# A change to a kernel

A Trainium2 kernel in Tile. Each change is traced through the code before it is run; then its result is given, and at the end why.

## The inputs

From the reference program:

~~~python
D_MODEL = 2048
BATCH = 1
SEQ = 256
DEPTH = 1
N_MEM = 256
N_MIXERS = 2
EXPAND = 2
INNER = EXPAND * D_MODEL
XA_HEADS = 4
XA_WIDTH = INNER // 4
XA_DIM = XA_WIDTH // XA_HEADS
MIX_WIDTH = INNER - XA_WIDTH
DN_HEAD_DIM = 128
DN_V_HEADS = MIX_WIDTH // DN_HEAD_DIM
DN_QK_HEADS = DN_V_HEADS // 2
DN_QK_WIDTH = DN_QK_HEADS * DN_HEAD_DIM
DN_CONV = 4
DN_CHUNK = 64
DN_MIX_COLS = 2 * DN_QK_WIDTH + MIX_WIDTH + 2 * DN_V_HEADS
DN_PROJ = DN_MIX_COLS + XA_WIDTH + INNER
SB_HEAD_DIM = 128
SB_HEADS = MIX_WIDTH // SB_HEAD_DIM
SB_BLOCK = 128
SB_MIX_COLS = 3 * MIX_WIDTH
SB_PROJ = SB_MIX_COLS + XA_WIDTH + INNER
EPS = 1e-6
kernel_name = "hybrid_deltanet_stickbreaking_memxattn"
_drawn_inputs = setup_inputs
def setup_inputs(seed: int = 0) -> dict:
    key = jax.random.key(seed)
    ks = jax.random.split(key, 20)
    f32 = jnp.float32
    n_dn = (DEPTH + N_MIXERS - 1) // N_MIXERS
    n_sb = DEPTH // N_MIXERS
    def dense(k, shape, fan_in):
        return jax.random.normal(k, shape, f32) * fan_in ** -0.5
    def gain(k, shape):
        return 1.0 + 0.02 * jax.random.normal(k, shape, f32)
    dt = jnp.exp(jax.random.uniform(ks[10], (n_dn, DN_V_HEADS), f32,
                                    minval=math.log(1e-3), maxval=math.log(1e-1)))
    return {
        "x": jax.random.normal(ks[0], (BATCH, SEQ, D_MODEL), f32),
        "mem": jax.random.normal(ks[1], (BATCH, N_MEM, D_MODEL), f32),
        "norm_g": gain(ks[2], (DEPTH, D_MODEL)),
        "mem_norm_g": gain(ks[3], (D_MODEL,)),
        "mem_w_kv": dense(ks[4], (DEPTH, D_MODEL, 2 * XA_WIDTH), D_MODEL),
        "xa_q_norm_g": gain(ks[5], (DEPTH, XA_DIM)),
        "xa_k_norm_g": gain(ks[6], (DEPTH, XA_DIM)),
        "w_out": dense(ks[7], (DEPTH, INNER, D_MODEL), INNER),
        "dn_w_in": dense(ks[8], (n_dn, D_MODEL, DN_PROJ), D_MODEL),
        "dn_conv_w": dense(ks[9], (n_dn, DN_CONV, 2 * DN_QK_WIDTH + MIX_WIDTH), DN_CONV),
        "dn_a_log": jnp.log(jax.random.uniform(ks[11], (n_dn, DN_V_HEADS), f32, minval=1.0, maxval=16.0)),
        "dn_dt_bias": dt + jnp.log(-jnp.expm1(-dt)),
        "dn_out_norm_g": gain(ks[12], (n_dn, DN_HEAD_DIM)),
        "sb_w_in": dense(ks[13], (n_sb, D_MODEL, SB_PROJ), D_MODEL),
        "sb_q_norm_g": gain(ks[14], (n_sb, SB_HEAD_DIM)),
        "sb_k_norm_g": gain(ks[15], (n_sb, SB_HEAD_DIM)),
    }
def setup_inputs(seed=0):
    import zlib
    import numpy as np
    out = dict(_drawn_inputs(seed))
    spreads = {}
    factors = {'norm_g': 3.636,
     'mem_norm_g': 8.0,
     'xa_q_norm_g': 8.0,
     'xa_k_norm_g': 8.0,
     'dn_out_norm_g': 6.763}
    for name, (base, spread) in spreads.items():
        noise = np.random.default_rng([zlib.crc32(name.encode()), seed]).standard_normal(out[name].shape)
        drawn = base * np.exp(spread * noise) if base else spread * noise
        out[name] = __import__('jax').numpy.asarray(drawn.astype(out[name].dtype))
    for name, factor in factors.items():
        out[name] = (out[name] * factor).astype(out[name].dtype)
    return out
~~~

## The kernel

This version passes the check below. Parts that the changes do not touch are left out, as marked.

~~~python
import heapq
from contextlib import ExitStack
import concourse.bass as bass
import concourse.tile as tile
from concourse import mybir
from concourse._compat import with_exitstack
F32 = mybir.dt.float32
F32R = mybir.dt.float32r
AF = mybir.ActivationFunctionType
ALU = mybir.AluOpType
AX = mybir.AxisListType
PSUM = bass.MemoryType.PSUM
DRAM = bass.MemoryType.DRAM
D_MODEL = 2048
SEQ = 256
N_MEM = 256
NKT = D_MODEL // 128
NPAIR = 12
NB = 2
C = 128
EPS = 1e-6
P_NG, P_MG, P_GQ, P_GK, P_GO, P_AL, P_DT, P_CW = 0, 16, 32, 34, 36, 37, 38, 40
N_PRM = P_CW + 48 * 4
K_ID, K_MU, K_ONE = 0, 128, 256
N_CST = 257
LOOK = 2
WARM = 7
XPACE = 3.0
HOP = 0.25
PINNED = 45.0
SLACK = 0.7
POLL = 0.3
CALM = 1.6
INV_CALM = 1.2
GATE_CALM = 1.6
LATE_DECAY = ("q", 3)
SPLIT = ("q", 9)
PLAN = [("V", 0), ("V", 1)] * 6 + [("V", 0)] * 2 + [("V", 1)] * 2
PLAN += [("K", 0)] * 8 + [("K", 1)] * 8 + [("ab", 0)]
def _tiles(*ts):
    for t in ts:
        PLAN.extend([t, t])
for _t in range(8):
    _tiles(("x", _t))
for _t in range(6):
    _tiles(("k", _t))
    PLAN.extend([("Z", 6 + _t // 3)] * (3, 3, 2, 4, 4, 0)[_t])
for _t in range(3):
    PLAN.extend([("Z", _t)] * 8)
for _t in range(NPAIR):
    _tiles(("q", _t), ("v", 2 * _t), ("v", 2 * _t + 1))
    if _t < 2:
# ... lines 53 to 57 left out
STREAM = [_k for _k in PLAN if _k[0] != "Z"] + [("z", _t) for _t in range(32) for _ in range(2)]
N_PLAIN = len(PLAN) - 64
@with_exitstack
def hybrid_kernel(ctx: ExitStack, tc: tile.TileContext, x, xT, memT, W, prm_d, cst_d, out):
    nc = tc.nc
    now, fin = [0.0], [0.0]
    def pin(ins):
        return tc.keep_in_program_order(ins) if PINNED is None or now[0] < PINNED else ins
    class Pinned:
        def __init__(self, eng):
            self.eng = eng
        def __getattr__(self, op):
            return lambda *a, **k: pin(getattr(self.eng, op)(*a, **k))
    te, sy = Pinned(nc.tensor), Pinned(nc.sync)
    class Engine:
        def __init__(self, eng, cost):
            self.eng, self.cost, self.end, self.table = eng, cost, 0.0, None
        def run(self, t, after=0.0):
            self.end = max(self.end, now[0], after) + t
            fin[0] = max(fin[0], self.end)
        def __getattr__(self, op):
            def call(*a, **k):
                self.run(self.cost(self, op, a, k))
                return pin(getattr(self.eng, op)(*a, **k))
            return call
    def width(ap):
        n = 1
        for d in ap.shape[1:]:
            n *= d
        return n
    def ve_cost(e, op, a, k):
        o_ = k.get("in_", k.get("out", a[0] if a else None))
        rate = 6.5 if op == "reciprocal" else 0.52 if op == "memset" else 1.04
        return 0.08 + width(o_) * rate / 1000.0 + 0.05 * (op == "scalar_tensor_tensor")
    def se_cost(e, op, a, k):
        t = 0.06 + width(a[0]) * 0.835 / 1000.0 + 0.1 * ("accum_out" in k)
        t += 0.09 * (not isinstance(k.get("scale", 1.0), float))
        if op == "activation" and a[2] in (AF.Exp, AF.Silu):
            t += 1.3 * (e.table != a[2])
            e.table = a[2]
        return t
    ve, se = Engine(nc.vector, ve_cost), Engine(nc.scalar, se_cost)
    po = Engine(nc.gpsimd, lambda e, op, a, k: 0.6)
    class Transfers:
        def dma_start(self, *a, **k):
            fin[0] = max(fin[0], now[0] + 3.0)
            return sy.dma_start(*a, **k)
    sd = Transfers()
    cp = ctx.enter_context(tc.tile_pool(name="cp", bufs=1))
    stp = ctx.enter_context(tc.tile_pool(name="stp", bufs=5))
    wp = ctx.enter_context(tc.tile_pool(name="wp", bufs=4))
    s2p = ctx.enter_context(tc.tile_pool(name="s2p", bufs=66))
    smp = ctx.enter_context(tc.tile_pool(name="smp", bufs=3))
    ps = ctx.enter_context(tc.tile_pool(name="ps", bufs=1, space=PSUM))
    dp = ctx.enter_context(tc.tile_pool(name="dp", bufs=1, space=DRAM))
    def S2(name, shape, dt=F32):
        return s2p.tile([128] + list(shape), dt, name=name, tag="s2")
    def SM(name, shape, bufs=3, dt=F32):
        n = 1
        for d in shape:
            n *= d
        if n > 128:
            return smp.tile([128] + list(shape), dt, name=name, tag="s1k", bufs=12)
        if n > 16:
            return smp.tile([128] + list(shape), dt, name=name, tag="s512", bufs=3)
        return smp.tile([128] + list(shape), dt, name=name, tag=name, bufs=bufs)
    PB = {"pa": 2, "m": 2, "tr": 1, "A": 2, "B": 1}
    idle = {tag: [0.0] * n for tag, n in PB.items()}
    held = {}
    def PS(tag, name):
        idle[tag].remove(min(idle[tag]))
        pt = ps.tile([128, 512], F32, name=name, tag=tag, bufs=PB[tag])
        held[id(pt)] = (tag, pt)
        return pt
    def spare(tag, n=1):
        return sum(t <= now[0] for t in idle[tag]) >= n
    def give(pt, t):
        idle[held.pop(id(pt))[0]].append(t)
    def bank(tag, name):
        yield from until(lambda: spare(tag))
        return PS(tag, name)
    heap = []
    nproc = [0]
    def mm(o_, lhsT, rhs, start, stop):
        n = width(rhs)
        if rhs.dtype == F32:
            now[0] += {32: 0.015, 64: 0.038}.get(rhs.shape[0], max(0.19, 4 * n / 2400.0))
        else:
            now[0] += max(0.092, n / 2400.0 + 0.017)
        te.matmul(o_, lhsT, rhs, start=start, stop=stop)
    def tr(o_, i_):
        now[0] += 0.093
        te.transpose(o_, i_, ident)
    def spawn(gen, delay=0.0):
        nproc[0] += 1
        heapq.heappush(heap, (now[0] + delay, nproc[0], gen))
    def step_side():
        while heap and heap[0][0] <= now[0]:
            _, _, g = heapq.heappop(heap)
            fin[0] = now[0]
            try:
                d = next(g)
                spawn(g, max(fin[0] - now[0], 0.0) + HOP if d is None else d)
            except StopIteration:
                pass
    def until(cond):
        while not cond():
            yield POLL
    def pe_soon():
        yield max(fin[0] - now[0], 0.0) + SLACK
    def hold(cond):
        t = now[0]
        while not cond():
            now[0] += 0.1
            step_side()
            assert now[0] < t + 60
    def calm(queued=CALM):
        while ve.end > now[0] + queued:
            yield ve.end - now[0] - queued
    cst = cp.tile([128, N_CST], F32, name="cst", tag="cst")
    prm = cp.tile([128, N_PRM], F32, name="prm", tag="prm")
    ident = cst[:, K_ID : K_ID + 128]
    ones = cst[:, K_ONE : K_ONE + 1]
    mhalf = cp.tile([128, 8], F32, name="mhalf", tag="mhalf")
    ve.memset(mhalf, -0.5)
    gqk = cp.tile([128, 2], F32, name="gqk", tag="gqk")
    warm = cp.tile([128, 512], mybir.dt.bfloat16, name="warm", tag="warm")
    ve.memset(warm, 0.0)
    wps = ps.tile([128, 512], F32, name="warm", tag="B", bufs=PB["B"])
    for _ in range(WARM):
        te.matmul(wps, warm[:, 0:128], warm, start=True, stop=True)
    now[0] = 4.0
    def rsqrt(o_, i_, n):
        po.tensor_tensor(out=o_, in0=i_, in1=mhalf[:, 0:n], op=ALU.pow)
    wpos, plain, zpos = [0], [0], {}
    ahead, raws = [], []
    free = [0.0] * 5
    dma = [0.0]
    def wraw():
        n = wpos[0]
        st = stp.tile([128, 1024], F32, name="st", tag="st")
        kind, t = PLAN[n]
        src, dst = st, st
        if kind == "Z":
            s4 = zpos.get(t, 0)
            zpos[t] = s4 + 1
            u = N_PLAIN + 8 * t
            data = W[u : u + 8].rearrange("(t f) p c -> f p t c", f=2)[s4 // 4][:, :, s4 % 4 * 256 : s4 % 4 * 256 + 256]
            src = st.rearrange("p (t k c) -> p k t c", t=4, k=2)
            dst = st.rearrange("p (t c) -> p t c", t=4)
        else:
            data = W[plain[0]]
            plain[0] += 1
            if kind == "ab":
                src = st.rearrange("p (k c) -> p k c", c=64)
        dma[0] = max(dma[0], free.pop(0)) + 1.46
        if n == 0:
            for a in range(2):
                w = slice(a * 512, (a + 1) * 512)
                sy.dma_start(dst[:, w], data[:, w])
        else:
            sy.dma_start(dst, data)
            if 2 * n < NKT:
                mem_load(2 * n)
        wpos[0] += 1
        raws.append((n, kind, st, src, dma[0] + 2.0))
    def first_loads():
        mst[0] = S2("mst", [512])
        for a in range(2):
            w = slice(a * 256, (a + 1) * 256)
            pin(nc.scalar.dma_start(mst[0][:, w], memT[0][:, w]))
            if a == 0:
                pin(nc.scalar.dma_start(prm[:, 0:P_CW], prm_d[:, 0:P_CW]))
    def wnext():
        while wpos[0] < len(PLAN) and free:
            wraw()
        n, kind, st, src, landed = raws.pop(0)
        wt = wp.tile([128, 2, 1024], F32R, name="wt", tag="wt")
        hi, lo = wt[:, 0, :], wt[:, 1, :]
        if kind == "Z":
            hi, lo = [h.rearrange("p (k t c) -> p k t c", k=2, t=4) for h in (hi, lo)]
        if kind == "ab":
            v = wt.rearrange("p a (k c) -> p (a k c)", c=64).rearrange("p (k a c) -> p k a c", a=2, c=64)
            hi, lo = v[:, :, 0, :], v[:, :, 1, :]
        parts = 2 if n == 0 else 1
        for a in range(parts):
            w = slice(a * 1024 // parts, (a + 1) * 1024 // parts)
            se.run(0.06 + 0.87 / parts, landed)
            pin(se.eng.copy(hi[:, w] if parts > 1 else hi, st[:, w] if parts > 1 else src))
            if parts > 1:
                mem_prep(a)
            ve.run(0.08 + 1.07 / parts, se.end)
            pin(ve.eng.tensor_tensor(out=lo[:, w] if parts > 1 else lo, in0=st[:, w] if parts > 1 else src,
                                 in1=hi[:, w] if parts > 1 else hi, op=ALU.subtract))
        free.append(ve.end)
        ahead.append((wt, ve.end))
    def wload():
        while (raws or wpos[0] < len(PLAN)) and len(ahead) <= LOOK:
            wnext()
        wt, t = ahead.pop(0)
        now[0] = max(now[0], t)
        return wt
    hs = [None] * NKT
    def proj_a(done, tag="pa"):
        hold(lambda: spare(tag))
        pt = PS(tag, "pa")
        for kt in range(NKT):
            if kt % 8 == 0:
                wt = wload()
            hold(lambda: hs[kt] is not None)
            c = slice(kt % 8 * 128, (kt % 8 + 1) * 128)
            mm(pt, wt[:, 0, c], hs[kt].rearrange("p a t -> p (a t)"), start=(kt == 0), stop=False)
            mm(pt[:, 256:512], wt[:, 1, c], hs[kt][:, 0, :], start=False, stop=(kt == NKT - 1))
            if kt == NKT - 1:
                done(pt)
            yield kt % 8 == 7
    def proj_ab(done):
        hold(lambda: spare("B"))
        pt = PS("B", "pab")
        wt = wload().rearrange("p a k -> p (a k)")
        for kt in range(NKT):
            hold(lambda: hs[kt] is not None)
            mm(pt, wt[:, kt * 128 : (kt + 1) * 128], hs[kt].rearrange("p a t -> p (a t)"), start=(kt == 0), stop=(kt == NKT - 1))
            if kt == NKT - 1:
                done(pt)
            yield kt == NKT - 1
    def halves(pt):
        raw = S2("raw", [2, 256])
        se.copy(raw.rearrange("p a t -> p (a t)"), pt)
        give(pt, se.end)
        yield
        ve.tensor_tensor(out=raw[:, 0, :], in0=raw[:, 0, :], in1=raw[:, 1, :], op=ALU.add)
        yield
        return raw[:, 0, :]
    def proj_b(steps, act, tag, done, before=None):
# ... lines 293 to 318 left out
    def mem_load(k0):
        mst[k0 // 2] = S2("mst", [512])
        dma[0] += 0.75
        sy.dma_start(mst[k0 // 2], memT[k0 // 4][:, k0 % 4 * 256 : k0 % 4 * 256 + 512])
# ... lines 323 to 336 left out
    def mem_piece(s):
        if not ahead:
            wnext()
            wnext()
        for kt in memq.pop(0) if memq else ():
            mem_prep(kt)
    def m_act(kt, r):
        return ms[kt][:, 0, r * 128 : (r + 1) * 128], ms[kt][:, 1, r * 128 : (r + 1) * 128]
    msq = []
    def mean_sq(sq, cols):
        pss = yield from bank("tr", "pss")
        for r in range(2):
            mm(pss[:, r : r + 1], sq[:, r * 128 : (r + 1) * 128], ones, start=True, stop=True)
        yield 0.2
        ve.tensor_scalar(out=cols, in0=pss[:, 0:2], scalar1=1.0 / D_MODEL, scalar2=EPS, op0=ALU.mult, op1=ALU.add)
        give(pss, ve.end)
    msm = cp.tile([128, 6], F32, name="msm", tag="msm")
    vm = [[None] * 2 for _ in range(2)]
    ready = set()
    def mem_stats():
        sy.dma_start(cst, cst_d)
        sy.dma_start(prm[:, P_CW:], prm_d[:, P_CW:])
        ve.tensor_tensor(out=gqk, in0=prm[:, P_GQ : P_GQ + 2], in1=prm[:, P_GK : P_GK + 2], op=ALU.mult)
        for a in range(1, 8):
            yield from until(lambda: len(msq) > a)
            yield
            ve.tensor_tensor(out=msq[0], in0=msq[0], in1=msq[a], op=ALU.add)
            yield from calm()
        ve.tensor_tensor(out=msq[0][:, 0:256], in0=msq[0][:, 0:256], in1=msq[0][:, 256:512], op=ALU.add)
        yield from pe_soon()
        yield from mean_sq(msq[0][:, 0:256], msm[:, 0:2])
        yield
        rsqrt(msm[:, 2:4], msm[:, 0:2], 2)
        ve.tensor_scalar(out=msm[:, 4:6], in0=msm[:, 0:2], scalar1=EPS, scalar2=None, op0=ALU.mult)
        ready.add("mem")
    def v_done(cb):
        def done(r, pt):
            def go():
                yield from until(lambda: "mem" in ready)
                vh, vl = S2("vmh", [512], F32R), S2("vml", [512], F32R)
                se.activation(vh, pt, AF.Copy, scale=msm[:, 2 + r : 3 + r])
                yield
                ve.scalar_tensor_tensor(out=vl, in0=pt, scalar=msm[:, 2 + r : 3 + r], in1=vh,
                                        op0=ALU.mult, op1=ALU.subtract)
                give(pt, ve.end)
                vm[r][cb] = (vh, vl)
            spawn(go())
        return done
    ssx = cp.tile([128, 4], F32, name="ssx", tag="ssx")
    def tok_prep():
        raw = []
        acc = S2("xacc", [512])
        for q in range(10):
            if q < 8:
                raw.append(S2("xraw", [512]))
                sy.dma_start(raw[q], xT[q // 2][:, q % 2 * 512 : q % 2 * 512 + 512])
            yield XPACE
            if q >= 2:
                sq = acc if q == 2 else S2("xsqk", [512])
                se.activation(sq, raw[q - 2], AF.Square)
                yield
                if q > 2:
                    ve.tensor_tensor(out=acc, in0=acc, in1=sq, op=ALU.add)
        ve.tensor_tensor(out=acc[:, 0:256], in0=acc[:, 0:256], in1=acc[:, 256:512], op=ALU.add)
        yield from pe_soon()
        yield from mean_sq(acc[:, 0:256], ssx[:, 2:4])
        yield
        rsqrt(ssx[:, 0:2], ssx[:, 2:4], 2)
        yield
        rbs = []
        for r in range(2):
            rb = SM("rbb", [128])
            ve.tensor_scalar(out=rb, in0=ident, scalar1=0.0, scalar2=ssx[:, r : r + 1], op0=ALU.mult, op1=ALU.add)
            rbs.append(rb)
        yield from pe_soon()
        rbp = yield from bank("m", "rbp")
        for r in range(2):
            mm(rbp[:, r * 128 : (r + 1) * 128], rbs[r], ident, start=True, stop=True)
        rbc = S2("rbc", [256])
        se.copy(rbc, rbp[:, 0:256])
        give(rbp, se.end)
        for q in range(8):
            new = []
            for k4 in range(2):
                kt = 2 * q + k4
                src = raw[q][:, k4 * 256 : (k4 + 1) * 256]
                hf = SM("hf", [256])
                ve.scalar_tensor_tensor(out=hf, in0=src, scalar=prm[:, P_NG + kt : P_NG + kt + 1], in1=rbc,
                                        op0=ALU.mult, op1=ALU.mult)
                new.append((kt, hf, S2("hkt", [2, 256], F32R)))
            yield
            for kt, hf, h in new:
                se.copy(h[:, 0, :], hf)
            yield
            for kt, hf, h in new:
                ve.tensor_tensor(out=h[:, 1, :], in0=hf, in1=h[:, 0, :], op=ALU.subtract)
                hs[kt] = h
    kT = [None] * 4
    def k_done(cb):
        ss = []
        kss = SM("kss", [12], 2)
        def done(r, pt):
            def go():
# ... lines 440 to 459 left out
                for r2 in range(2):
                    give(ss[r2], ve.end)
                yield from pe_soon()
                for hh in range(2):
                    sls = [kn[r2][:, hh * 256 : (hh + 1) * 256] for r2 in range(2)]
                    pk = yield from bank("m", "pk")
                    for r2 in range(2):
                        for dt in range(2):
                            tr(pk[:, dt * 256 + r2 * 128 : dt * 256 + (r2 + 1) * 128], sls[r2][:, dt * 128 : (dt + 1) * 128])
                    yield 0.3
                    kh, kl = S2("kTh", [2, 256], F32R), S2("kTl", [2, 256], F32R)
                    for dt in range(2):
                        se.activation(kh[:, dt, :], pk[:, dt * 256 : (dt + 1) * 256], AF.Copy, scale=gqk[:, dt : dt + 1])
                    yield
                    for dt in range(2):
                        ve.scalar_tensor_tensor(out=kl[:, dt, :], in0=pk[:, dt * 256 : (dt + 1) * 256],
                                                scalar=gqk[:, dt : dt + 1], in1=kh[:, dt, :],
                                                op0=ALU.mult, op1=ALU.subtract)
                    give(pk, ve.end)
                    yield
                    kT[2 * cb + hh] = (kh, kl)
            spawn(go())
        return done
    def small(name, shape):
        return cp.tile([128] + shape, F32, name=name, tag=name)
    gcc, bet = small("gcc", [NB, 24]), small("bet", [NB, 24])
    egc, ekd = small("egc", [24]), small("ekd", [24])
    dD, dT = [None] * NPAIR, [None] * NPAIR
    ra, rbeta = slice(0, 24), slice(32, 56)
    dgc = dp.tile([24, 256], F32, name="dgc", tag="dgc")
    dgl = dp.tile([1, 24], F32, name="dgl", tag="dgl")
    def gates(pt):
        abl = S2("abl", [256])
        yield 0.2
        ab = yield from halves(pt)
        se.copy(abl[0:64], ab[64:128])
        yield
        ve.tensor_tensor(out=ab[0:64], in0=ab[0:64], in1=abl[0:64], op=ALU.add)
        def G(name):
            return S2(name, [256])
        gx, gn, gu, gs, gp, gc2 = G("gx"), G("gn"), G("gu"), G("gs"), G("gp"), G("gc2")
        nA = SM("nA", [2], 1)
        yield
        ve.tensor_scalar(out=gx[ra], in0=ab[ra], scalar1=prm[ra, P_DT : P_DT + 1], scalar2=None, op0=ALU.add)
        ve.tensor_scalar(out=gn[rbeta], in0=ab[rbeta], scalar1=-1.0, scalar2=80.0, op0=ALU.mult, op1=ALU.min)
        ve.scalar_tensor_tensor(out=gn[ra], in0=gx[ra], scalar=-1.0, in1=gx[ra], op0=ALU.mult, op1=ALU.min)
        yield
        se.activation(nA[ra, 0:1], prm[ra, P_AL : P_AL + 1], AF.Exp)
        se.activation(gu[ra], gn[ra], AF.Exp)
        se.activation(gu[rbeta], gn[rbeta], AF.Exp)
        yield
        ve.tensor_scalar(out=nA[ra, 1:2], in0=nA[ra, 0:1], scalar1=-1.0, scalar2=None, op0=ALU.mult)
        ve.tensor_scalar(out=gs[ra], in0=gu[ra], scalar1=2.0, scalar2=None, op0=ALU.add)
        ve.tensor_scalar(out=gs[rbeta], in0=gu[rbeta], scalar1=1.0, scalar2=None, op0=ALU.add)
        ve.reciprocal(gn[ra], gs[ra])
        yield
        yield from calm(GATE_CALM)
        beta = G("beta")
        ve.reciprocal(beta[rbeta], gs[rbeta])
        yield
        yield from calm(GATE_CALM)
        ve.tensor_tensor(out=gs[ra], in0=gu[ra], in1=gn[ra], op=ALU.mult)
        ve.tensor_tensor(out=gn[ra], in0=gs[ra], in1=gs[ra], op=ALU.mult)
        ve.tensor_scalar(out=gp[ra], in0=gn[ra], scalar1=1.0 / 15, scalar2=None, op0=ALU.mult)
        for d in (13, 11, 9, 7, 5, 3):
            yield
            yield from calm(GATE_CALM)
            ve.scalar_tensor_tensor(out=gp[ra], in0=gp[ra], scalar=1.0 / d, in1=gn[ra], op0=ALU.add, op1=ALU.mult)
        ve.scalar_tensor_tensor(out=gp[ra], in0=gp[ra], scalar=1.0, in1=gs[ra], op0=ALU.add, op1=ALU.mult)
        yield
        yield from calm(GATE_CALM)
        ve.tensor_scalar(out=gx[ra], in0=gx[ra], scalar1=0.0, scalar2=None, op0=ALU.max)
        ve.scalar_tensor_tensor(out=gp[ra], in0=gp[ra], scalar=2.0, in1=gx[ra], op0=ALU.mult, op1=ALU.add)
        ve.tensor_scalar(out=gp[ra], in0=gp[ra], scalar1=nA[ra, 1:2], scalar2=None, op0=ALU.mult)
        cur, nxt = gp, gc2
        for s in (1, 2, 4, 8, 16, 32, 64):
            yield
            yield from calm(GATE_CALM)
            cv = cur[ra].rearrange("h (n c) -> h n c", n=NB)
            nv = nxt[ra].rearrange("h (n c) -> h n c", n=NB)
            ve.tensor_tensor(out=nv[:, :, s:C], in0=cv[:, :, s:C], in1=cv[:, :, 0 : C - s], op=ALU.add)
            ve.tensor_copy(nv[:, :, 0:s], cv[:, :, 0:s])
            cur, nxt = nxt, cur
        yield
        gcT = cur
        sd.dma_start(dgc, gcT[ra])
        sd.dma_start(dgl.rearrange("o h -> h o"), gcT[ra, C - 1 : C])
        yield
        glb = S2("glb", [24])
        sd.dma_start(glb, dgl.to_broadcast([128, 24]))
        yield from pe_soon()
        pc = []
        for _ in range(2):
            pc.append((yield from bank("m", "pc")))
        pcv = [t[:, 0:48].rearrange("p (n h) -> p n h", n=NB) for t in pc]
        for a, (src, rr) in enumerate(((gcT, ra), (beta, rbeta))):
            for b in range(NB):
                mm(pcv[a][:, b, :], src[rr, b * C : (b + 1) * C], cst[rr, K_ID + rr.start : K_ID + rr.stop],
# ... lines 558 to 573 left out
        def load(p):
            es[p] = S2("erow", [2, 256])
            sy.dma_start(es[p], dgc[2 * p : 2 * p + 2].unsqueeze(0).to_broadcast([128, 2, 256]))
# ... lines 577 to 599 left out
            def go():
                yield 0.2
                qh, ql, sq = xq[hd]
                qf = yield from halves(pt)
                se.copy(qh[:, dt, :], qf)
                se.activation(sq[:, dt, :], qf, AF.Square)
                yield
                ve.tensor_tensor(out=ql[:, dt, :], in0=qf, in1=qh[:, dt, :], op=ALU.subtract)
                if dt == 1:
                    yield from attend(hd, qh, ql, sq)
            spawn(go())
        return done
    def exact(o_, ahl, bhl, start, stop):
        mm(o_, ahl[0], bhl[0], start=start, stop=False)
        mm(o_, ahl[0], bhl[1], start=False, stop=False)
        mm(o_, ahl[1], bhl[0], start=False, stop=stop)
# ... lines 616 to 660 left out
        c0 = (hd % 2) * 256
# ... lines 662 to 676 left out
        se.activation(acc, raw, AF.Copy, scale=prm[:, w0 + 3 : w0 + 4])
# ... lines 678 to 685 left out
    KQ = [None] * NPAIR
    srk = small("srk", [NPAIR, NB])
    sN, sV, sR = small("sN", [NB, 24]), small("sV", [NB, 24]), small("sR", [24])
    N2 = [None] * NPAIR
    Y = [None] * NPAIR
    grams = set()
    def k_tile_done(p):
        def done(pt):
            KQ[p] = S2("kq", [2, 256])
            spawn(conv(pt, 12 + p, KQ[p][:, 0, :], f"k{p}"))
            spawn(gram(p), 1.0)
        return done
    def bh(t, p, b=None):
        return t[:, :, 2 * p : 2 * p + 2] if b is None else t[:, b, 2 * p : 2 * p + 2]
# ... lines 700 to 725 left out
        N2[p], dD[p] = d, None
# ... lines 727 to 729 left out
    dN = [dp.tile([24, 129 * C], F32, name=f"dN{g}", tag=f"dN{g}") for g in range(2)]
    dY = [dp.tile([96, 32, 32], F32, name=f"dY{g}", tag=f"dY{g}") for g in range(2)]
    dX = [dp.tile([96, 32, 32], F32, name=f"dX{g}", tag=f"dX{g}") for g in range(2)]
    def mat(t):
        return t[:, 0 : C * C].rearrange("s (r c) -> s r c", c=C)
    def diag(t):
        return (t.rearrange("s (k e) -> (s k) e", k=4)[:, 0 : 32 * C]
                .rearrange("p (r c) -> p r c", c=C)[:, :, 0:32])
    def inverse(g):
        yield from until(lambda: all(p in grams for p in range(6 * g, 6 * g + 6)))
        yield 0.5
        nn = [S2("inN", [16, 32])[0:96] for _ in range(2)]
        xt = [S2("inXT", [16, 32])[0:96] for _ in range(2)]
        for f in range(2):
            sd.dma_start(nn[f], diag(dN[g])[:, 16 * f : 16 * f + 16])
        for f in range(2):
            po.memset(xt[f], 0.0)
        yield
        for f in range(2):
            po.memset(xt[f].rearrange("s c r -> s (c r)")[:, 16 * f : 512 : 33], 1.0)
        yield
        for i in range(1, 32):
            yield from calm(INV_CALM)
            work = []
            for f in range(2):
                w, j0 = min(16, i - 16 * f), 16 * f
                if w > 0:
                    tm = S2("inT", [16 * 32])[0:96]
                    work.append((f, w, j0, tm[:, 0 : w * (i - j0)].rearrange("s (c j) -> s c j", c=w)))
            for f, w, j0, tv in work:
                ve.tensor_tensor(out=tv, in0=xt[f][:, 0:w, j0:i],
                                 in1=nn[i // 16][:, i % 16, j0:i].unsqueeze(1).to_broadcast([96, w, i - j0]), op=ALU.mult)
            for f, w, j0, tv in work:
                ve.tensor_reduce(out=xt[f][:, 0:w, i], in_=tv, axis=AX.X, op=ALU.add)
            if len(work) == 1:
                ve.run(0.25)
        yield
        xn = nn
        for f in range(2):
            for e in range(2):
                ve.tensor_copy(xn[e][:, :, 16 * f : 16 * f + 16], xt[f][:, :, 16 * e : 16 * e + 16].rearrange("s c r -> s r c"))
        yield
        for f in range(2):
            sd.dma_start(dY[g][:, 16 * f : 16 * f + 16], xt[f])
        for f in range(2):
            sd.dma_start(dX[g][:, 16 * f : 16 * f + 16], xn[f])
        yield
        nat = dX[g].rearrange("(s k) r c -> k r s c", k=4)
        tsp = dY[g].rearrange("(s k) r c -> k r s c", k=4)
        for q in range(3):
            xs = S2("XN", [8, 64])
            ys = [S2("Y", [4, C]) for _ in range(2)]
            for t in [xs] + ys:
                po.memset(t, 0.0)
            yield
            for e in range(2):
                for k, r0, c0 in ((0, 64 * e, 0), (1, 64 * e + 32, 32), (2, 96 - 64 * e, 0)):
                    sd.dma_start(xs[r0 : r0 + 32, 4 * e : 4 * e + 4, c0 : c0 + 32],
                                 nat[k][:, 8 * q + 4 * e : 8 * q + 4 * e + 4])
            for p2 in range(2):
                s0 = 8 * q + 4 * p2
                for k in range(4):
                    b = slice(32 * k, 32 * k + 32)
                    sd.dma_start(ys[p2][b, :, b], tsp[k][:, s0 : s0 + 4])
            yield
            yield from merge(6 * g + 2 * q, xs, ys)
    def merge(p0, xs, ys):
        n2 = [N2[p0 + e].rearrange("r b h c -> r (b h) c") for e in range(2)]
        ef = [(e, f) for e in range(2) for f in (0, 64)]
        def at(e, f):
            r = 64 * e if f == 0 else 96 - 64 * e
            return slice(r, r + 32)
        pm = yield from bank("m", "pm")
        a1, y12, x21 = [pm[:, w * 128 : w * 128 + 128].rearrange("r (s c) -> r s c", s=4) for w in range(3)]
        a = SM("Am", [4, 32])
        for s_ in range(4):
            for e, f in ef:
                mm(a1[at(e, f), s_, :], n2[e][f + 32 : f + 64, s_, f : f + 32], ys[e][f + 32 : f + 64, s_, f + 32 : f + 64],
                   start=True, stop=True)
        yield 0.2
        se.copy(a, a1)
        yield from pe_soon()
        for s_ in range(4):
            for e, f in ef:
                r = at(e, f)
                mm(y12[r, s_, :], xs[r, 4 * e + s_, 0:32], a[r, s_, :], start=True, stop=True)
            for e in range(2):
                r = at(e, 0)
                mm(x21[r, s_, :], a[r, s_, :], xs[r, 4 * e + s_, 0:32], start=True, stop=True)
        yield 0.2
        for e in range(2):
            se.copy(xs[64 * e + 32 : 64 * e + 64, 4 * e : 4 * e + 4, 0:32], x21[at(e, 0)])
        for e, f in ef:
            se.copy(ys[e][f : f + 32, :, f + 32 : f + 64], y12[at(e, f)])
        give(pm, se.end)
        yield from pe_soon()
        pm2 = yield from bank("m", "pm2")
        a2, yab = [pm2[:, w * 256 : w * 256 + 256].rearrange("r (s c) -> r s c", s=4) for w in range(2)]
        A2 = SM("A2", [4, 64])
        for s_ in range(4):
            for e in range(2):
                mm(a2[64 * e : 64 * e + 64, s_, :], n2[e][64:128, s_, 0:64], ys[e][64:128, s_, 64:128], start=True, stop=True)
        yield 0.2
        se.copy(A2, a2)
        yield from pe_soon()
        for s_ in range(4):
            for e in range(2):
                r = slice(64 * e, 64 * e + 64)
                mm(yab[r, s_, :], xs[r, 4 * e + s_, :], A2[r, s_, :], start=True, stop=True)
        yield 0.2
        for e in range(2):
            se.copy(ys[e][0:64, :, 64:128], yab[64 * e : 64 * e + 64])
        give(pm2, se.end)
        yield from pe_soon()
        for e in range(2):
            Y[p0 + e], N2[p0 + e] = ys[e].rearrange("r (b h) c -> r b h c", b=NB), None
    yhi, ylo = [None] * 16, [None] * 16
    zs = [None] * 8
    def x_act(kt, r):
        hold(lambda: hs[kt] is not None)
        return hs[kt][:, 0, r * 128 : (r + 1) * 128], hs[kt][:, 1, r * 128 : (r + 1) * 128]
    def z_done(cb):
        def done(r, pt):
            if r == 0:
                zs[cb] = [S2("zs", [512]) for _ in range(2)]
            spawn(silu(pt, cb, r), 0.2)
        return done
    def silu(pt, cb, r):
        se.activation(zs[cb][r], pt, AF.Silu)
        give(pt, se.end)
        yield
        ready.add(f"z{cb}{r}")
    yf = [None] * 16
    def split_y():
        for j in [12, 13, 14, 15] + list(range(NPAIR)):
            yield from until(lambda: yf[j] is not None)
            pt = yield from bank("m", "pyT")
            for h in range(2):
                for b in range(NB):
# ... lines 869 to 874 left out
            if j < 12:
                g = prm[:, P_GO : P_GO + 1]
                se.activation(hi, pt, AF.Copy, scale=g)
                yield
                ve.scalar_tensor_tensor(out=lof, in0=pt, scalar=g, in1=hi, op0=ALU.mult, op1=ALU.subtract)
            else:
                se.copy(hi, pt)
                yield
                ve.tensor_tensor(out=lof, in0=pt, in1=hi, op=ALU.subtract)
            give(pt, ve.end)
            ylo[j] = lo
            yield from pe_soon()
    def gate_xa(hd):
        cb = 6 + hd // 2
        yield from until(lambda: {f"z{cb}0", f"z{cb}1"} <= ready and xag[hd] is not None)
        xa = xag[hd]
        for r in range(2):
            ve.tensor_tensor(out=xa[:, r, :], in0=xa[:, r, :], in1=zs[cb][r][:, hd % 2 * 256 : hd % 2 * 256 + 256], op=ALU.mult)
        yield
        yf[12 + hd] = xa
    vps = [None] * NPAIR
    def q_done(p):
        def done(pt):
            spawn(conv(pt, p, KQ[p][:, 1, :], f"q{p}"))
        return done
    def v_tile_done(p, i):
        def done(pt):
            if i == 0:
                vps[p] = S2("vp", [2, 256])
            spawn(conv(pt, 24 + 2 * p + i, vps[p][:, i, :], f"v{p}{i}"))
            if i == 1:
                spawn(delta(p), 1.0)
        return done
    def delta(p):
# ... lines 909 to 926 left out
        for b in range(NB):
            for h in range(2):
                w = (2 * b + h) * C
                se.activation(vs[:, b, h, :], vt[:, w : w + C], AF.Copy, scale=sV[:, b, 2 * p + h : 2 * p + h + 1])
        give(vt, se.end)
        kch, kcl = SM("kch", [2, C], dt=F32R), SM("kcl", [2, C], dt=F32R)
        se.copy(kch, pkv[:, 0:4:2, :])
        km = SM("km", [2, C])
        ve.tensor_tensor(out=km, in0=pkv[:, 1:4:2, :], in1=cst[:, K_MU : K_MU + C].unsqueeze(1).to_broadcast([128, 2, C]),
                         op=ALU.mult)
        aT = S2("aT", [NB, 2, C])
        ve.tensor_tensor(out=aT, in0=km.unsqueeze(2).to_broadcast([128, NB, 2, C]), in1=dt, op=ALU.mult)
        yield
        ve.tensor_tensor(out=kcl, in0=pkv[:, 0:4:2, :], in1=kch, op=ALU.subtract)
        give(pk, ve.end)
        yield from pe_soon()
        A = yield from bank("A", "pU0")
        for h in range(2):
            mm(A[:, h * C : (h + 1) * C], y[:, 0, h, :], vs[:, 0, h, :], start=True, stop=True)
        yield 0.2
        u0s, u0 = SM("u0s", [2, C]), SM("u0", [2, C])
        ve.tensor_tensor(out=u0s, in0=A[:, 0:256].rearrange("j (h e) -> j h e", h=2),
                         in1=ekd[:, h2].unsqueeze(2).to_broadcast([128, 2, C]), op=ALU.mult)
        se.copy(u0.rearrange("j h e -> j (h e)"), A[:, 0:256])
        yield
        uh, ul = SM("uh", [2 * C], dt=F32R), SM("ul", [2 * C], dt=F32R)
        u0f = u0s.rearrange("j h e -> j (h e)")
        se.copy(uh, u0f)
        yield
        ve.tensor_tensor(out=ul, in0=u0f, in1=uh, op=ALU.subtract)
        yield from pe_soon()
        exact(A[:, 256:512], (kch[:, 0, :], kcl[:, 0, :]), (uh, ul), start=True, stop=True)
        B = yield from bank("B", "pO0")
        for h in range(2):
            mm(B[:, h * C : (h + 1) * C], aT[:, 0, h, :], u0[:, h, :], start=True, stop=True)
        yield 0.2
        for h in range(2):
            ve.scalar_tensor_tensor(out=vs[:, 1, h, :], in0=A[:, 256 + h * C : 256 + (h + 1) * C],
                                    scalar=sR[:, 2 * p + h : 2 * p + h + 1], in1=vs[:, 1, h, :], op0=ALU.mult, op1=ALU.add)
        give(A, ve.end)
        o = S2("o", [NB, 2, C])
        se.copy(o[:, 0].rearrange("c h e -> c (h e)"), B[:, 0:256])
        yield from pe_soon()
        for h in range(2):
            mm(B[:, 256 + h * C : 256 + (h + 1) * C], y[:, 1, h, :], vs[:, 1, h, :], start=True, stop=True)
        A = yield from bank("A", "pO1")
        exact(A[:, 256:512], (kch[:, 1, :], kcl[:, 1, :]), (uh, ul), start=True, stop=True)
        yield 0.2
        u1 = SM("u1", [2, C])
        se.copy(u1.rearrange("j h e -> j (h e)"), B[:, 256:512])
        give(B, se.end)
        oq = SM("oq", [2, C])
        for h in range(2):
            se.activation(oq[:, h, :], A[:, 256 + h * C : 256 + (h + 1) * C], AF.Copy, scale=egc[:, 2 * p + h : 2 * p + h + 1])
        yield from pe_soon()
        for h in range(2):
            mm(A[:, h * C : (h + 1) * C], aT[:, 1, h, :], u1[:, h, :], start=True, stop=True)
        pq = yield from bank("tr", "pqs")
        for b in range(NB):
            mm(pq[:, b : b + 1], q2[:, b * C : (b + 1) * C], ones, start=True, stop=True)
        yield 0.2
        ve.tensor_tensor(out=o[:, 1], in0=A[:, 0:256].rearrange("c (h e) -> c h e", h=2), in1=oq, op=ALU.add)
        give(A, ve.end)
        eq, e4 = SM("eq", [NB], 2), SM("e4", [3, NB, 2], 2)
        ve.tensor_scalar(out=eq, in0=pq[:, 0:NB], scalar1=EPS, scalar2=EPS * 128, op0=ALU.add, op1=ALU.mult)
        give(pq, ve.end)
        ready.add(f"d{p}")
        yield
        for b in range(NB):
            for h in range(2):
                junk = SM("ojunk", [C])
                se.activation(junk, o[:, b, h, :], AF.Square, accum_out=e4[:, 0, b, h : h + 1])
        yield
        cb, c0 = p // 2, p % 2 * 256
        yield from until(lambda: {f"z{cb}0", f"z{cb}1"} <= ready)
        ve.scalar_tensor_tensor(out=e4[:, 1], in0=e4[:, 0], scalar=1.0 / 128,
                                in1=eq.unsqueeze(2).to_broadcast([128, NB, 2]), op0=ALU.mult, op1=ALU.add)
# ... lines 1004 to 1006 left out
        for b in range(NB):
            for h in range(2):
                ve.scalar_tensor_tensor(out=o[:, b, h, :], in0=o[:, b, h, :], scalar=e4[:, 2, b, h : h + 1],
                                        in1=zs[cb][b][:, c0 + h * C : c0 + (h + 1) * C], op0=ALU.mult, op1=ALU.mult)
        yield
        yf[p] = o.rearrange("c b h e -> c b (h e)")
    order = []
    for j in [12, 13, 14, 15] + list(range(NPAIR)):
        order += [2 * j, 2 * j + 1]
    def y_act(kt, r):
        hold(lambda: ylo[kt // 2] is not None)
        return (yhi[kt // 2][:, kt % 2, r * 128 : (r + 1) * 128], ylo[kt // 2][:, kt % 2, r * 128 : (r + 1) * 128])
    def out_done(cb, res):
        def done(r, pt):
            def go():
                yield 0.2
                n = 2 if cb == 3 and r == 1 else 1
                for a in range(n):
                    w = slice(a * 512 // n, (a + 1) * 512 // n)
                    ve.tensor_tensor(out=res[r][:, w], in0=pt[:, w], in1=res[r][:, w], op=ALU.add)
                    sy.dma_start(out[r * 128 : (r + 1) * 128, cb * 512 + w.start : cb * 512 + w.stop], res[r][:, w])
                give(pt, ve.end)
            spawn(go())
        return done
    kts = list(range(NKT))
    def process(kind, t):
        if kind == "V":
            return proj_b(kts, m_act, "pa" if t else "A", v_done(t), mem_piece)
        if kind == "K":
            return proj_b(kts, m_act, "pa" if t else "A", k_done(t))
        if kind == "ab":
            return proj_ab(lambda pt: spawn(gates(pt)))
        if kind == "o":
            res = [S2("res", [512]) for _ in range(2)]
            for r in range(2):
                sy.dma_start(res[r], x[r * 128 : (r + 1) * 128, t * 512 : (t + 1) * 512])
            return proj_b(order, y_act, "A" if t % 2 else "pa", out_done(t, res))
        if kind == "v":
            return proj_a(v_tile_done(t // 2, t % 2))
        if kind == "Z":
            return proj_b(kts, x_act, "pa" if t in (1, 3, 4, 5) else "A", z_done(t))
        return proj_a({"x": xq_done, "k": k_tile_done, "q": q_done}[kind](t), "A" if kind == "x" and t < 2 else "pa")
    first_loads()
    spawn(mem_stats(), 8.0)
    spawn(tok_prep(), 8.0)
    spawn(inverse(0))
    spawn(inverse(1))
    for hd in range(4):
        spawn(gate_xa(hd))
    open_ = {}
    for key in PLAN:
        if key == SPLIT and key not in open_:
            spawn(split_y())
        if key == LATE_DECAY and key not in open_:
            spawn(decay(range(6, NPAIR), dT, False))
        if key not in open_:
            open_[key] = process(*key)
        for end in open_[key]:
            step_side()
            if end:
                break
    while heap:
        now[0] = max(now[0], heap[0][0])
        step_side()
    assert not heap
def kernel(x, mem, norm_g, mem_norm_g, mem_w_kv, xa_q_norm_g, xa_k_norm_g, w_out,
# ... lines 1073 to 1075 left out
    import concourse.bacc as _bacc
    import concourse.tile as _tile
    from concourse.bass_utils import run_bass_kernel_spmd as _run
    f = np.float32
    x2, m2 = np.asarray(x)[0], np.asarray(mem)[0]
    w_in, w_kv, w_o = np.asarray(dn_w_in)[0], np.asarray(mem_w_kv)[0], np.asarray(w_out)[0]
    def a_tiles(w):
        k, c = w.shape
        t = w.reshape(2, 8, 128, c // 128, 128)
        return t.transpose(3, 0, 2, 1, 4).reshape(-1, 128, 1024)
    def b_tiles(w, order):
        k, c = w.shape
        t = w.reshape(k // 256, 2, 128, c // 512, 512)[order]
        return t.transpose(3, 0, 2, 1, 4).reshape(-1, 128, 1024)
# ... lines 1090 to 1092 left out
    mix = {"q": a_tiles(w_in[:, 0:1536]), "k": a_tiles(w_in[:, 1536:3072]), "v": a_tiles(w_in[:, 3072:6144]),
           "x": a_tiles(w_in[:, 6192:7216]), "z": a_tiles(w_in[:, 7216:11312]),
           "V": b_tiles(w_kv[:, 1024:2048], list(range(8))), "K": b_tiles(w_kv[:, 0:1024], list(range(8))),
           "ab": ab.reshape(NKT, 128, 64).transpose(1, 0, 2).reshape(1, 128, 1024),
           "o": b_tiles(w_o, [12, 13, 14, 15] + list(range(NPAIR)))}
    halves = {"V": 8, "K": 8, "ab": 1, "o": 16}
    seen, seq = {}, []
# ... lines 1100 to 1103 left out
    W = np.ascontiguousarray(np.stack(seq))
    def tok_t(a):
        return np.ascontiguousarray(a.T.reshape(4, 4, 128, 256).transpose(0, 2, 1, 3).reshape(4, 128, 1024))
    def col(v):
        return np.asarray(v).reshape(-1, 128).T
    prm = np.zeros((128, N_PRM), f)
# ... lines 1110 to 1124 left out
    args = [nc.dram_tensor(n, a.shape, mybir.dt.from_np(a.dtype), kind="ExternalInput").ap() for n, a in arrays.items()]
    o = nc.dram_tensor("out_0_dram", (SEQ, D_MODEL), F32, kind="ExternalOutput").ap()
# ... lines 1127 to 1131 left out
~~~

## The check

Each version is built for the chip and then run in the instruction-level simulator with its race detector on. The run must end, and the outputs must be finite and agree with the reference within bounds. A version can fail by a data race, a semaphore race, a deadlock, NaN or inf, wrong values, a read of memory that it has not written, or a refusal by the build. The simulator fills memory that was never written with NaN and refuses most reads of bytes that still belong to an earlier tile. Tile gives a tile its slot at its first write; tiles of one tag take their slots in the order in which the code first writes them, while other ready work may be reordered; a deadlock over slots is found when the kernel is built. The race detector takes semaphore waits and drains, with what follows from them, as order. Queue order serves between TensorE's matmuls and transposes, except in the row-tile case below; on another engine it does not order a compute instruction's write after an earlier compute instruction's read, whatever the distance. It also counts as data races, when nothing orders them, two engines on one PSUM bank and 32-partition quadrant, reads included; two matmuls from different row tiles of one tiling mode into one bank and quadrant; and two Pool instructions in which different Q7 cores both read or both write the same 16 partitions, the cores being counted from each operand's start partition. A wait on an engine's compute instruction covers its earlier compute instructions. Most reads of SBUF or PSUM bytes last written under another tensor's name are refused, padding included.

## Change 1, to the kernel above

~~~diff
--- before.py
+++ after.py
@@ -24,13 +24,14 @@
 K_ID, K_MU, K_ONE = 0, 128, 256
 N_CST = 257
 LOOK = 2
-WARM = 7
+WARM = 8
 XPACE = 3.0
 HOP = 0.25
 PINNED = 45.0
 SLACK = 0.7
 POLL = 0.3
 CALM = 1.6
+LAND = 6.0
 INV_CALM = 1.2
 GATE_CALM = 1.6
 LATE_DECAY = ("q", 3)
@@ -106,7 +107,7 @@
     cp = ctx.enter_context(tc.tile_pool(name="cp", bufs=1))
     stp = ctx.enter_context(tc.tile_pool(name="stp", bufs=5))
     wp = ctx.enter_context(tc.tile_pool(name="wp", bufs=4))
-    s2p = ctx.enter_context(tc.tile_pool(name="s2p", bufs=66))
+    s2p = ctx.enter_context(tc.tile_pool(name="s2p", bufs=61))
     smp = ctx.enter_context(tc.tile_pool(name="smp", bufs=3))
     ps = ctx.enter_context(tc.tile_pool(name="ps", bufs=1, space=PSUM))
     dp = ctx.enter_context(tc.tile_pool(name="dp", bufs=1, space=DRAM))
@@ -222,12 +223,11 @@
         wpos[0] += 1
         raws.append((n, kind, st, src, dma[0] + 2.0))
     def first_loads():
+        pin(nc.scalar.dma_start(prm[:, 0:P_CW], prm_d[:, 0:P_CW]))
         mst[0] = S2("mst", [512])
         for a in range(2):
             w = slice(a * 256, (a + 1) * 256)
             pin(nc.scalar.dma_start(mst[0][:, w], memT[0][:, w]))
-            if a == 0:
-                pin(nc.scalar.dma_start(prm[:, 0:P_CW], prm_d[:, 0:P_CW]))
     def wnext():
         while wpos[0] < len(PLAN) and free:
             wraw()
@@ -504,7 +504,7 @@
         ve.tensor_scalar(out=gn[rbeta], in0=ab[rbeta], scalar1=-1.0, scalar2=80.0, op0=ALU.mult, op1=ALU.min)
         ve.scalar_tensor_tensor(out=gn[ra], in0=gx[ra], scalar=-1.0, in1=gx[ra], op0=ALU.mult, op1=ALU.min)
         yield
-        se.activation(nA[ra, 0:1], prm[ra, P_AL : P_AL + 1], AF.Exp)
+        tc.keep_in_program_order(se.activation(nA[ra, 0:1], prm[ra, P_AL : P_AL + 1], AF.Exp))
         se.activation(gu[ra], gn[ra], AF.Exp)
         se.activation(gu[rbeta], gn[rbeta], AF.Exp)
         yield
@@ -774,75 +774,89 @@
         for f in range(2):
             sd.dma_start(dX[g][:, 16 * f : 16 * f + 16], xn[f])
         yield
+        yield from until(lambda: g == 0 or "y5" in ready)
         nat = dX[g].rearrange("(s k) r c -> k r s c", k=4)
         tsp = dY[g].rearrange("(s k) r c -> k r s c", k=4)
-        for q in range(3):
-            xs = S2("XN", [8, 64])
-            ys = [S2("Y", [4, C]) for _ in range(2)]
-            for t in [xs] + ys:
-                po.memset(t, 0.0)
-            yield
-            for e in range(2):
-                for k, r0, c0 in ((0, 64 * e, 0), (1, 64 * e + 32, 32), (2, 96 - 64 * e, 0)):
-                    sd.dma_start(xs[r0 : r0 + 32, 4 * e : 4 * e + 4, c0 : c0 + 32],
-                                 nat[k][:, 8 * q + 4 * e : 8 * q + 4 * e + 4])
-            for p2 in range(2):
-                s0 = 8 * q + 4 * p2
-                for k in range(4):
-                    b = slice(32 * k, 32 * k + 32)
-                    sd.dma_start(ys[p2][b, :, b], tsp[k][:, s0 : s0 + 4])
-            yield
-            yield from merge(6 * g + 2 * q, xs, ys)
-    def merge(p0, xs, ys):
-        n2 = [N2[p0 + e].rearrange("r b h c -> r (b h) c") for e in range(2)]
+        for k in range(4):
+            b = slice(32 * k, 32 * k + 32)
+            sd.dma_start(yall[b, :, b], tsp[k])
+        for e in range(2):
+            for k, r0, c0 in ((0, 64 * e, 0), (1, 64 * e + 32, 32), (2, 96 - 64 * e, 0)):
+                sd.dma_start(xall[r0 : r0 + 32, e, :, c0 : c0 + 32], nat[k][:, 12 * e : 12 * e + 12])
+        yield LAND
+        yield from merge(g)
+    yall = cp.tile([128, 24 * C], F32, name="Y", tag="Y").rearrange("r (s c) -> r s c", c=C)
+    xall = cp.tile([128, 24 * 64], F32, name="XN", tag="XN").rearrange("r (e s c) -> r e s c", e=2, c=64)
+    def blank():
+        for e in range(2):
+            po.memset(yall[:, 12 * e : 12 * e + 12, :], 0.0)
+            yield 5.0
+        po.memset(xall, 0.0)
+    def merge(g):
+        n2 = [[N2[6 * g + 3 * e + i].rearrange("r b h c -> r (b h) c") for i in range(3)] for e in range(2)]
         ef = [(e, f) for e in range(2) for f in (0, 64)]
+        def nt(e, s_):
+            return n2[e][s_ // 4][:, s_ % 4, :]
         def at(e, f):
             r = 64 * e if f == 0 else 96 - 64 * e
             return slice(r, r + 32)
-        pm = yield from bank("m", "pm")
-        a1, y12, x21 = [pm[:, w * 128 : w * 128 + 128].rearrange("r (s c) -> r s c", s=4) for w in range(3)]
-        a = SM("Am", [4, 32])
-        for s_ in range(4):
+        def banks(n):
+            yield from until(lambda: spare("m", n))
+            return [PS("m", "pm") for _ in range(n)]
+        def part(pt, c):
+            return pt[:, 0 : 12 * 32].rearrange("r (s c) -> r s c", c=c)
+        (pm,) = yield from banks(1)
+        a1, a = part(pm, 32), S2("Am", [12, 32])
+        for s_ in range(12):
             for e, f in ef:
-                mm(a1[at(e, f), s_, :], n2[e][f + 32 : f + 64, s_, f : f + 32], ys[e][f + 32 : f + 64, s_, f + 32 : f + 64],
+                mm(a1[at(e, f), s_, :], nt(e, s_)[f + 32 : f + 64, f : f + 32], yall[f + 32 : f + 64, 12 * e + s_, f + 32 : f + 64],
                    start=True, stop=True)
         yield 0.2
         se.copy(a, a1)
-        yield from pe_soon()
-        for s_ in range(4):
+        give(pm, se.end)
+        yield from pe_soon()
+        pms = yield from banks(2)
+        y12, x21 = [part(t, 32) for t in pms]
+        for s_ in range(12):
             for e, f in ef:
                 r = at(e, f)
-                mm(y12[r, s_, :], xs[r, 4 * e + s_, 0:32], a[r, s_, :], start=True, stop=True)
+                mm(y12[r, s_, :], xall[r, e, s_, 0:32], a[r, s_, :], start=True, stop=True)
             for e in range(2):
                 r = at(e, 0)
-                mm(x21[r, s_, :], a[r, s_, :], xs[r, 4 * e + s_, 0:32], start=True, stop=True)
+                mm(x21[r, s_, :], a[r, s_, :], xall[r, e, s_, 0:32], start=True, stop=True)
         yield 0.2
         for e in range(2):
-            se.copy(xs[64 * e + 32 : 64 * e + 64, 4 * e : 4 * e + 4, 0:32], x21[at(e, 0)])
+            se.copy(xall[64 * e + 32 : 64 * e + 64, e, :, 0:32], x21[at(e, 0)])
+        give(pms[1], se.end)
         for e, f in ef:
-            se.copy(ys[e][f : f + 32, :, f + 32 : f + 64], y12[at(e, f)])
-        give(pm, se.end)
-        yield from pe_soon()
-        pm2 = yield from bank("m", "pm2")
-        a2, yab = [pm2[:, w * 256 : w * 256 + 256].rearrange("r (s c) -> r s c", s=4) for w in range(2)]
-        A2 = SM("A2", [4, 64])
-        for s_ in range(4):
+            se.copy(yall[f : f + 32, 12 * e : 12 * e + 12, f + 32 : f + 64], y12[at(e, f)])
+        give(pms[0], se.end)
+        yield from pe_soon()
+        pms = yield from banks(2)
+        A2 = [S2("A2", [6, 64]) for _ in range(2)]
+        for s_ in range(12):
             for e in range(2):
-                mm(a2[64 * e : 64 * e + 64, s_, :], n2[e][64:128, s_, 0:64], ys[e][64:128, s_, 64:128], start=True, stop=True)
-        yield 0.2
-        se.copy(A2, a2)
-        yield from pe_soon()
-        for s_ in range(4):
+                mm(part(pms[s_ // 6], 64)[64 * e : 64 * e + 64, s_ % 6, :], nt(e, s_)[64:128, 0:64],
+                   yall[64:128, 12 * e + s_, 64:128], start=True, stop=True)
+        yield 0.2
+        for i in range(2):
+            se.copy(A2[i], part(pms[i], 64))
+            give(pms[i], se.end)
+        yield from pe_soon()
+        pms = yield from banks(2)
+        for s_ in range(12):
             for e in range(2):
                 r = slice(64 * e, 64 * e + 64)
-                mm(yab[r, s_, :], xs[r, 4 * e + s_, :], A2[r, s_, :], start=True, stop=True)
-        yield 0.2
-        for e in range(2):
-            se.copy(ys[e][0:64, :, 64:128], yab[64 * e : 64 * e + 64])
-        give(pm2, se.end)
-        yield from pe_soon()
-        for e in range(2):
-            Y[p0 + e], N2[p0 + e] = ys[e].rearrange("r (b h) c -> r b h c", b=NB), None
+                mm(part(pms[s_ // 6], 64)[r, s_ % 6, :], xall[r, e, s_, :], A2[s_ // 6][r, s_ % 6, :], start=True, stop=True)
+        yield 0.2
+        for i in range(2):
+            for e in range(2):
+                s0 = 12 * e + 6 * i
+                se.copy(yall[0:64, s0 : s0 + 6, 64:128], part(pms[i], 64)[64 * e : 64 * e + 64])
+            give(pms[i], se.end)
+        yield from pe_soon()
+        for p in range(6):
+            Y[6 * g + p], N2[6 * g + p] = yall[:, 4 * p : 4 * p + 4, :].rearrange("r (b h) c -> r b h c", b=NB), None
     yhi, ylo = [None] * 16, [None] * 16
     zs = [None] * 8
     def x_act(kt, r):
@@ -969,6 +983,7 @@
         yield from pe_soon()
         for h in range(2):
             mm(B[:, 256 + h * C : 256 + (h + 1) * C], y[:, 1, h, :], vs[:, 1, h, :], start=True, stop=True)
+        ready.add(f"y{p}")
         A = yield from bank("A", "pO1")
         exact(A[:, 256:512], (kch[:, 1, :], kcl[:, 1, :]), (uh, ul), start=True, stop=True)
         yield 0.2
@@ -1049,6 +1064,7 @@
     first_loads()
     spawn(mem_stats(), 8.0)
     spawn(tok_prep(), 8.0)
+    spawn(blank(), 100.0)
     spawn(inverse(0))
     spawn(inverse(1))
     for hd in range(4):
~~~

### Trace

1. Diff in order.
- `WARM` 7→8: one more bf16 matmul into `wps` (tag "B"). `LAND = 6.0` is a delay.
- `s2p` bufs 66→61: tag "s2", five slots fewer.
- `first_loads`: the `prm` DMA moves ahead of the `mst` DMAs on the scalar queue.
- `gates`: the `nA` Exp is kept in program order.
- `inverse`: per-q tiles go; DMAs fill shared `yall` and `xall`; group 1 waits on "y5".
- `yall`, `xall`: new `cp` tiles, `[128, 24*C]` and `[128, 24*64]` F32.
- `blank`: Pool memsets of both.
- `merge(g)`: six heads-pairs at once, "m" banks, `Am` and `A2` moved from `smp` to `s2p`.
- `delta`: `ready.add(f"y{p}")`. Main: `spawn(blank(), 100.0)`.

2. `WARM`: eight start=True, stop=True matmuls of `warm` into one bank; `warm` is set by `ve.memset(warm, 0.0)`. TensorE to TensorE, same operands and same row tile: order is the queue's. Closed.

3. `first_loads`: `prm[:, 0:P_CW]` is still written once, before `mst`; later reads depend on the DMA's own semaphore. `mem_stats` writes the disjoint columns `P_CW:`. Order among DMAs carries no data. The program-order pin on `nA` adds no edge against the code order, and the other activations follow it. Closed.

4. Space. Does 61 slots pay for the two new tiles? The change frees 5 × 2048 = 10240 B. It adds `yall` 24 × 128 × 4 = 12288 B and `xall` 24 × 64 × 4 = 6144 B, together 18432 B. Net growth is 8192 B per partition, so the total has to be formed.
- `stp`: 5 × 1024 × 4 = 20480.
- `wp`: `[128, 2, 1024]` F32R, 4 × 8192 = 32768.
- `s2p`: the largest tiles are `[512]` or `[2, 256]`, 2048 B; 61 × 2048 = 124928.
- `smp`: "s1k" holds `[2, C]` and `[256]` tiles, 12 × 1024 = 12288; "s512" holds `rbb` `[128]`, 3 × 512 = 1536.
- Subtotal 192000.
- `yall` and `xall`: 18432, giving 210432.
- `cst` 257 × 4 = 1028, `prm` 232 × 4 = 928, `warm` 512 × 2 = 1024: 2980, giving 213412.
- `gcc`, `bet`, `sN`, `sV`: 4 × 192 = 768. `egc`, `ekd`, `srk`, `sR`: 4 × 96 = 384. `mhalf`, `gqk`, `msm`, `ssx`: 4 × 32 padded = 128. Giving 214692.
- Small `smp` tags: `kss` 2 × 64, `nA` 32, `eq` 2 × 32, `e4` 2 × 64: 352. With `cst` padded to 1056 (28 more), 215072.

5. The limit. The Trainium skill's SBUF page gives 224 KiB active per partition less a 16 KiB descriptor scratch, about 208 KiB = 212992 B. The new total of 215072 is 2080 B over it; even without any padding or the small tags, 213412 is 420 B over. The passing kernel's total by the same accounting is 215072 − 8192 = 206880, which fits with 6112 B to spare, so the accounting agrees with the passing version.

6. Could something in the sum not be live at once? All pools are opened by `ctx.enter_context` at the head and closed only at the end, so they stand side by side. `yall` and `xall` are taken from `cp`, which has bufs=1 and one tag each ("Y", "XN"), so they share with nothing. Does dropping the old tiles reduce a tag? `Am` `[4, 32]` was in "s512" and `A2` `[4, 64]` in "s1k"; both tags stay for `rbb`, `hf`, `u0` and others, with explicit bufs. The old `XN` and `Y` were ordinary "s2" slots. Nothing else shrinks. Left-out lines (parts of `attend`, `conv`, `decay`, `gram`) can only add tags. The lines that construct the builder object are left out too, so a smaller scratch reservation there cannot be seen and is not assumed.

7. Remaining places. `blank` against `inverse(0)`: the memsets are emitted near 100, 105 and 110 on the modelled clock. `inverse(0)` needs grams 0 to 5; 49 weight tiles (16 V, 16 K, 1 ab, 16 x) at 1.46 precede the first k tile, and the 31-step inverse follows. The DMAs into the diagonal blocks come after the memsets in program order, and Tile orders them by their overlap.

8. Group 1 reuses `yall`. Blocks rewritten: four diagonals by DMA, rows f:f+32 of columns f+32:f+64, and rows 0:64 of columns 64:128. The lower blocks stay at the zeros of `blank`, as the inverse is upper triangular here. In `xall`, e=0 uses rows 0:32 and 32:64, and rows 96:128 for the third block; e=1 uses 64:96, 96:128 and 32:64. The x21 copy goes to rows 32:64 and 96:128, columns 0:32. Rows 0:32, columns 32:64 stay zero for e=0. Values agree in both groups, as long as each delta of group 0 has emitted its reads of `y` by "y5"; the printed line adds "y5" after the read `y[:, 1, h, :]`. How deltas are kept in sequence is in left-out lines.

9. `merge` banks: `part` takes 384 columns, 1536 B of a 2 KiB bank. `spare("m", 2)` asks for both "m" banks at once, each later given back through `give`; waiting only polls. Does `at` put two row tiles into one quadrant? In y12 the operands and the output of each matmul share r, so each quadrant has one row tile; a1 uses row groups 32:64 for f=0 (outputs 0:32, 64:96) and 96:128 for f=64 (outputs 96:128, 32:64), so distinct quadrants. `Am` and `A2` in "s2" are 1536 B, within 2048.

10. Weighing. Logic, banks and zero blocks of the batched merge hold on the printed lines. The certain fault is step 4 and 5: 215072 B against about 208 KiB per partition, met while the kernel is built and before anything runs. The remaining doubt is an unseen scratch setting. Forecast: the build refuses the kernel for lack of SBUF space.

Verdict before the run: the build refuses it (chance of passing: 24 in 100).

### Result

The version was refused by the build.

~~~text
ValueError: Not enough space for pool "smp" with 14.03125 kb per partition, max_allocated=0 in MemoryType.SB. There was 11.65625 kb per partition left
  Pool allocated at kernel.py:111
  line 1144, in kernel: hybrid_kernel(tc, *args, o)
~~~

## Trying a fix

Steps 4 and 5 found this fault: "smp" asks for 14.03125 kb with 11.65625 kb left, so 2.375 kb, 2432 B, are missing after `yall` and `xall` joined `cp` against only five `s2p` slots surrendered. One 2048 B slot falls short; two supply 4096 B.

~~~diff
--- before.py
+++ after.py
@@ -108,5 +108,5 @@
     stp = ctx.enter_context(tc.tile_pool(name="stp", bufs=5))
     wp = ctx.enter_context(tc.tile_pool(name="wp", bufs=4))
-    s2p = ctx.enter_context(tc.tile_pool(name="s2p", bufs=61))
+    s2p = ctx.enter_context(tc.tile_pool(name="s2p", bufs=59))
     smp = ctx.enter_context(tc.tile_pool(name="smp", bufs=3))
     ps = ctx.enter_context(tc.tile_pool(name="ps", bufs=1, space=PSUM))
~~~

Two slots fewer leave 15.65625 kb for the 14.03125 kb of "smp", a margin of 1664 B. The long-lived `Y` and `XN` tiles no longer take "s2" slots, which makes room for the cut. The risk is a slot deadlock: "s2" still holds `hkt`, `kq`, the N2 tiles and the batched `Am` and `A2`, and several users stand in left-out lines. The batched merge has also never run, so a hidden fault there remains possible. Chance of passing: 72 in 100.

The patched version passed the check.

The run confirms that two slots of `s2p` cover the shortage and that 59 slots bring no slot deadlock; the patched version was not run on a chip. The patch cures the fault for the check. Its cost is two slots of "s2". Three slots of "s1k", 3072 B, would also cover the bytes, but no run tested that. In the forecast, "the N2 tiles" in "s2" is a guess: the line that makes `d` is left out.

## Why change 1 failed

The rule is that pools open together must fit the usable partition. It comes from the message; the 208 KiB of the Trainium skill's SBUF page agrees with it closely. Before the change the lines were protected by spare room: net growth of 8192 B less the shortage leaves 5760 B, which the old kernel did not use.

On a chip. The build refuses this version, so no program exists and nothing reaches a chip.

The trace in hindsight. Steps 4 and 5 decided it, from the right cause.

Step 5, "2080 B over it": the message gives 2432 B. Its "6112 B to spare" is 5760 B by the message. The sum lacked 192 B in `smp` (14176 B summed against 14368 B).

Step 7, "near 100, 105 and 110": `spawn(blank(), 100.0)` adds to a clock at 4.0, so about 104, 109 and 114.

The refusal settles the unseen scratch doubt of step 10. The patched version's pass settles the checker's view of the batched merge, including the sequence of deltas that step 8 left to unprinted lines.

To carry over. When slots of a pool are traded for persistent tiles, add up bytes freed against bytes taken, and compare the net growth with the partition's spare room over all pools open together.
